# A change to a kernel

A Trainium2 kernel in raw Bass. Each change is traced through the code before it is run; then its result is given, and at the end why.

## The inputs

From the reference program:

~~~python
D_MODEL = 1024
BATCH = 1
SEQ = 256
DEPTH = 2
DEC_BATCH = 8
DEC_SEQ = 8
PAST_LEN = 2048
PAGE_SIZE = 128
N_META = 16
SSD_EXPAND = 2
D_INNER = SSD_EXPAND * D_MODEL
HEAD_DIM = 64
N_HEADS = D_INNER // HEAD_DIM
N_GROUPS = 4
D_STATE = 128
CONV_K = 4
CONV_DIM = D_INNER + 2 * N_GROUPS * D_STATE
CHUNK = 128
POOL_WINDOWS = (2, 4, 8, 16)
N_POOL_GROUPS = 4
POOL_DIM = D_MODEL
POOL_GROUP_DIM = POOL_DIM // N_POOL_GROUPS
MAX_WIN = 16
D_FF = ((8 * D_MODEL // 3 + 127) // 128) * 128
IN_COLS = D_INNER + CONV_DIM + N_HEADS + POOL_DIM + 2 * D_MODEL
EPS = 1e-6
kernel_name = 'hybrid_ssd_pool_macaron_decode_step'
~~~

The reference program's inputs, by name, type and shape:

~~~text
x_prompt: float32 [1, 256, 1024]
x_sample: float32 [8, 8, 1024]
state_ssm: float32 [2, 8, 32, 64, 128]
state_conv: float32 [2, 8, 3, 3072]
state_pool: float32 [2, 8, 15, 1024]
meta_tokens: float32 [16, 1024]
ln_ffn1_pre: float32 [2, 1024]
ln_ffn1_post: float32 [2, 1024]
ffn1_w_in: float32 [2, 1024, 5632]
ffn1_w_out: float32 [2, 2816, 1024]
ln_mix_pre: float32 [2, 1024]
ln_mix_post: float32 [2, 1024]
w_in: float32 [2, 1024, 8224]
conv_w: float32 [2, 4, 3072]
conv_b: float32 [2, 3072]
dt_bias: float32 [2, 32]
a_log: float32 [2, 32]
d_skip: float32 [2, 32]
ssd_norm: float32 [2, 2048]
w_ssd_branch: float32 [2, 2048, 1024]
pool_w: float32 [2, 4, 256, 256]
pool_scale: float32 [2, 1024]
w_pool_branch: float32 [2, 1024, 1024]
w_out: float32 [2, 1024, 1024]
ln_ffn2_pre: float32 [2, 1024]
ln_ffn2_post: float32 [2, 1024]
ffn2_w_in: float32 [2, 1024, 5632]
ffn2_w_out: float32 [2, 2816, 1024]
~~~

## The kernel

This version passes the check below. Parts that the changes do not touch are left out, as marked.

~~~python
from contextlib import ExitStack
import concourse.bass as bass
from concourse import mybir
from concourse.alu_op_type import AluOpType as ALU
ACT = mybir.ActivationFunctionType
F32 = mybir.dt.float32
F32R = mybir.dt.float32r
P = 128
D_MODEL, D_FF, D_INNER, DEPTH = 1024, 2816, 2048, 2
N_HEADS, HEAD_DIM, N_GROUPS, D_STATE = 32, 64, 4, 128
SEQS, STEPS, N_META, SEQ = 8, 8, 16, 256
CONV_K, MAX_WIN = 4, 16
EPS = 1e-6
KD, KF, KI = D_MODEL // P, D_FF // P, D_INNER // P
SAMPLE = SEQS * STEPS
T = SAMPLE + N_META + SEQ
CHUNKS = [(0, SAMPLE + N_META), (SAMPLE + N_META, P), (SAMPLE + N_META + P, P)]
TOUT = SAMPLE + SEQ
OUT_CHUNKS = [(0, P), (P, P), (2 * P, TOUT - 2 * P)]
NXBC = KI + 2 * N_GROUPS
HIST = CONV_K - 1
CSTRIDE = STEPS + HIST
CW = SEQS * CSTRIDE + HIST + N_META + SEQ
CP = SEQS * CSTRIDE
PHIST = MAX_WIN - 1
PSTRIDE = STEPS + PHIST
PW = SEQS * PSTRIDE + PHIST + N_META + SEQ
PP = SEQS * PSTRIDE
CKEEP = HIST * (SEQS + 1)
PKEEP = PHIST * (SEQS + 1)
UT = 8
RING = 4
OUT_UNITS = 3
AHEAD = 2
G_F1A, G_F1B, G_MA, G_MB, G_F2A, G_F2B = (KD * i for i in range(6))
G_SSD = 6 * KD
G_D = G_SSD + KI
G_PS = G_D + KI
G_CB = G_PS + KD
G_CW = G_CB + NXBC
G_DTB = G_CW + CONV_K * NXBC
G_AL = G_DTB + N_HEADS
NPAR = G_AL + N_HEADS
C_ID = 0
# ... lines 45 to 48 left out
C_ONE = C_LAT0 + P
C_META = C_ONE + P
C_SEL = C_META + P
C_BLK = C_SEL + N_HEADS
C_CNT = C_BLK + SEQS
NCON = C_CNT + 4 * PHIST
N_G = 2 * (2 * KF + KD) + 1 + 2 * N_GROUPS + 2 * KI + 3 * KD + KD + 2 * KD + KD
N_A = 3 * KD
N_B = 2 * KF + KI + 3 * KD
N_HI = N_A + N_B
N_VAL = 2 * KF + KI + 5 * KD
N_GATE = 2 * KF + KI + 2 * KD
N_SQ = 3 * KD + 3 * KD + KI
N_SUM = 3 * KD
N_XSUM = 3 * (KD - 1)
N_STAT = 7
N_PBT = 2
ST_F1A, ST_F1B, ST_MA, ST_Y, ST_MB, ST_F2A, ST_F2B = range(N_STAT)
V_F1, V_X1, V_Y = KD, KD + KF, 2 * KD + KF
V_U = V_Y + KI
V_MG, V_X2, V_F2 = V_U + KD, V_U + 2 * KD, V_U + 3 * KD
H_F1, H_X1, H_Y = KD, KD + KF, 2 * KD + KF
H_U = H_Y + KI
# ... lines 72 to 74 left out
MASKED = -30000.0
PW_UNITS = (2, 1, 1)
PHASES = {
# ... lines 78 to 81 left out
U0, M0 = {}, {}
UNITS = N_M = 0
for _name, (_u, _m) in PHASES.items():
    U0[_name], M0[_name] = UNITS, N_M
    UNITS, N_M = UNITS + _u, N_M + _m
assert N_M == N_G and UNITS % RING == 0 and SEQS == UT
def z_at(t, last):
    return 2 * t + (1 if last else 2)
def slot_of(phase, n):
    return (U0[phase] + n) % RING
def z_bank(last):
    return SB_BANK if last else Z_BANK
TILES_PER_GROUP = KI // N_GROUPS
XS_BANK, Z_BANK = 1, 0
CB_BANK = [(g + 2) % N_GROUPS for g in range(N_GROUPS)]
U_BANK, GATE_BANK, SB_BANK = 1, 2, 3
SO = SEQS * P + P
DK = 3 * N_HEADS
def without_meta(L, stat):
    return L == DEPTH - 1 and stat in (ST_F2A, ST_F2B)
def width(L, stat):
    return TOUT if without_meta(L, stat) else T
def rep(ap, n, at):
    v = ap.unsqueeze(at)
    shape = list(v.shape)
    shape[at] = n
    return v.broadcast_to(shape)
def seqs(ap, stride):
    return ap.rearrange("p (b s) -> p b s", s=stride)
def build(nc, x_in, wts, par_in, con_in, own_dram, cst_in, pst_in, ssm_in, y_out, ssm_out, conv_out, pool_out):
    with ExitStack() as ctx:
        def sb(name, shape, dt=F32):
            return ctx.enter_context(nc.sbuf_tensor(name, shape, dt))
        def sem(name):
            return ctx.enter_context(nc.semaphore(name))
# ... lines 117 to 123 left out
        ahi = sb("ahi", [P, KD, T], F32R)
        alo = sb("alo", [P, KD, T], F32R)
# ... lines 126 to 129 left out
        bc = sb("bc", [P, 2 * N_GROUPS, T])
# ... lines 131 to 142 left out
        tb_at = -(-nc.sbuf_base // align) * align
        t_b = sb("t_b", [P, RING, T])
        sq = sb("sq", [P, RING, T])
        xp = sb("xp", [P, CW])
        cst = sb("cst", [P, NXBC, SEQS * HIST])
        cso = sb("cso", [P, 2, CKEEP])
        ea = sb("ea", [P, N_HEADS])
        ss = sb("ss", [P, T], F32R)
        lst = sb("lst", [P, T], F32R)
        dec = sb("dec", [P, 2 * DK + SEQS * N_HEADS])
        rx = sb("rx", [P, 2, T], F32R)
        ztile = sb("ztile", [P, P])
        st = sb("st", [P, SEQS * P])
        eab = sb("eab", [P, 2, T])
        class Carve:
            def __init__(self, ap):
                self.ap, self.at = ap, 0
            def take(self, *shape, rows=P):
                n = 1
                for d in shape:
                    n *= d
                v = self.ap[0:rows, self.at:self.at + n]
                self.at += n
                if len(shape) > 1:
                    names = "abc"[:len(shape)]
                    v = v.rearrange(f"p ({' '.join(names)}) -> p {' '.join(names)}", **dict(zip(names, shape)))
                return v
        def flat(t):
            return t[:, :, :].rearrange("p a b -> p (a b)")
        c = Carve(flat(fo))
        cb = c.take(N_GROUPS, T)
        pst = c.take(2, P)
# ... lines 175 to 200 left out
        gb = [ctx.enter_context(nc.psum_tensor(f"gb{i}", [P, 512], F32)) for i in range(RING)]
        kb = [ctx.enter_context(nc.psum_tensor(f"kb{i}", [P, 512], F32)) for i in range(4)]
# ... lines 203 to 225 left out
        consts = sem("constants_ready")
        cv_in = sem("conv_sum_ready")
        xbc_done = sem("xbc_tile_ready")
# ... lines 229 to 242 left out
        l_full = sem("log_l_ready")
        l_exp = sem("l_ready")
        e_exp = sem("decay_per_channel_ready")
        st_dec = sem("states_decayed")
        xt_full = sem("x_transposed")
        xd_done = sem("xdt_ready")
        b_ready = sem("group_b_in_place")
        bm_ready = sem("group_b_apart")
        m_done = sem("masked_cb_ready")
        cs_full = sem("chunk_states_ready")
        p_done = sem("states_chained")
        yi_full = sem("intra_products_ready")
        y_full = sem("y_products_ready")
        y_read = sem("y_products_read")
        su_full = sem("sample_update_ready")
        so_done = sem("new_states_ready")
        so_free = sem("new_states_stored")
        st_landed = sem("states_landed")
        s_ph = sem("pool_history_landed")
        xp_in = sem("conv_input_in_place")
        hist_in = sem("conv_history_in_place")
        cso_done = sem("conv_rows_staged")
        cso_free = [sem(f"conv_rows_stored{i}") for i in range(2)]
        pso_done = sem("pool_rows_staged")
        pso_free = sem("pool_rows_stored")
        s_out = sem("y_stored")
        def cc(c, n=P, rows=P):
            return con[0:rows, c:c + n]
        def held(L, stat):
            return (fo, x) if without_meta(L, stat) else (x, fo)
        def tri(c):
            return (C_TRI0 if c == 0 else C_TRI1)
        block = ctx.enter_context(nc.Block())
        @block.sync
        def _(sp_):
            def unit(u, slot):
                sp_.wait_ge(w_rawfree, u + 1)
                sp_.dma_start(wraw[:, slot, :], wts[u, :, :]).then_inc(w_landed[slot], 16)
            def units(L, u0, u1):
                with sp_.Fori(u0 // RING, u1 // RING) as i:
                    for s in range(RING):
                        unit(L * UNITS + RING * i + s, s)
# ... lines 285 to 293 left out
        def _(pool):
            pool.sem_inc(w_rawfree, RING)
            def lo(u, s):
                pool.wait_ge(w_hi, u + 1)
                pool.tensor_tensor(wlo[:, s, :], wraw[:, s, :], whi[:, s, :].bitcast(F32), ALU.subtract).then_inc(w_lo, 1)
                pool.wait_ge(w_lo, u + 1)
                pool.sem_inc(w_rawfree, 1)
            def ahead(L, u):
                lo(L * UNITS + u + AHEAD, (u + AHEAD) % RING)
            def run(L, u0, u1):
                n = (u1 - u0) // RING
                with pool.Fori(0, n) as i:
                    for s in range(RING):
                        lo(L * UNITS + u0 + AHEAD + RING * i + s, (u0 + AHEAD + s) % RING)
                for u in range(u0 + n * RING, u1):
                    ahead(L, u)
            def sum_x(L, u, n, s0):
                w = width(L, (ST_F1A, ST_MA, ST_F2A)[n])
                ahead(L, u)
                ahead(L, u + 1)
                for k in range(1, KD):
                    pool.wait_ge(sq_done, L * N_SQ + s0 + k + 1)
                    if k == 1:
                        pool.tensor_tensor(acc[:, 0:w], sq[:, 0, 0:w], sq[:, 1, 0:w], ALU.add).then_inc(x_sum, 1)
                    else:
                        pool.wait_ge(x_sum, L * N_XSUM + n * (KD - 1) + k - 1)
                        pool.tensor_tensor(acc[:, 0:w], acc[:, 0:w], sq[:, k % RING, 0:w], ALU.add).then_inc(x_sum, 1)
            def ssd_step(L, t, q, last):
                u = U0["ssd"] + 2 * t
                if not last:
                    lo(L * UNITS + u + 1 + AHEAD, slot_of("ssd", 2 * q + 1 + AHEAD))
                pool.wait_ge(dec_done, L + 1)
                pool.wait_ge(st_landed, 16 * (L * KI + t) + 16)
                pool.wait_ge(so_free, 16 * (L * KI + t) + 16)
                ds_ = dec[:, 2 * DK:].rearrange("p (b h) -> p b h", b=SEQS)[:, :, bass.ds(2 * t, 2)]
                pool.tensor_tensor(so[:, 0:SEQS * P].rearrange("p (b h d) -> p b h d", b=SEQS, h=2),
                                   st[:, :].rearrange("p (b h d) -> p b h d", b=SEQS, h=2), rep(ds_, HEAD_DIM, 3), ALU.mult).then_inc(st_dec, 1)
                lo(L * UNITS + U0["ssd"] + z_at(t, last) + AHEAD, slot_of("ssd", z_at(q + 2, last) + AHEAD))
            for s in range(AHEAD):
                lo(s, s)
            for L in range(DEPTH):
                sum_x(L, 0, 0, 0)
                if L == 0:
                    pool.wait_ge(s_con, 32)
                    pool.tensor_copy(maskr[:, :], own_in[:, 0:2 * P])
                    pool.tensor_copy(identr[:, :], cc(C_ID))
                    pool.tensor_copy(halfr[0:HEAD_DIM, :], own_in[0:HEAD_DIM, 2 * P:4 * P]).then_inc(consts, 1)
                run(L, 2, U0["dt"])
                sum_x(L, U0["dt"], 1, S_X1)
# ... lines 343 to 352 left out
        def _(act):
            act.sem_inc(xbc_done, 1)
            def load_x(half):
                k = slice(KD // 2 * half, KD // 2 * (half + 1))
                act.dma_start(x[:, k, :], x_in[:, k, :]).then_inc(s_x[half], 16)
            load_x(0)
            act.dma_start(par[:, :, :], par_in).then_inc(s_x[0], 16)
            def split(u, slot):
                act.wait_ge(w_free, u + 1)
                act.activation(whi[:, slot, :], wraw[:, slot, :], ACT.Copy).then_inc(w_hi, 1)
            def ahead(L, phase, n, step=0):
                slot = slot_of(phase, n + AHEAD)
                u = L * UNITS + step + (U0[phase] + n + AHEAD)
                at = L * (UNITS // RING * 16) + step * (16 // RING) + (U0[phase] + n + AHEAD - slot) * (16 // RING) + 16
                act.wait_ge(w_landed[slot], at)
                split(u, slot)
            def root(L, n):
                act.wait_ge(stat_full, L * N_STAT + n + 1)
                e = 1 if n in (ST_F1B, ST_F2B) else 0
                scale = (4.0 if e else 1.0) / (D_INNER if n == ST_Y else D_MODEL)
                act.activation(rtok[:, 0, :], kb[1][:, 0:3], ACT.Sqrt, bias=eps[:, e:e + 1], scale=scale).then_inc(sd_done, 1)
            def fourth_unit(L, phase, full):
                n = 1 + AHEAD
                u, slot = L * UNITS + U0[phase] + n, slot_of(phase, n)
                act.wait_ge(w_landed[slot], L * (UNITS // RING * 16) + (U0[phase] + n - slot) * (16 // RING) + 16)
                act.wait_ge(g_full, full)
                act.activation(whi[:, slot, :], wraw[:, slot, :], ACT.Copy).then_inc(w_hi, 1)
            def split_x(L, gain, n, v0, phase):
                w = width(L, (ST_F1A, ST_MA, ST_F2A)[n])
# ... lines 382 to 384 left out
                for k in range(KD):
                    act.wait_ge(val_in, L * N_VAL + v0 + k + 1)
                    act.activation(ahi[:, k, 0:w], xb[:, k, 0:w], ACT.Copy, scale=par[:, L, gain + k:gain + k + 1]).then_inc(hi_done, 1)
                    if k >= RING:
                        act.wait_ge(x_sum, L * N_XSUM + n * (KD - 1) + max(1, k - RING))
# ... lines 390 to 392 left out
            def ffn_in(L, ph_, v0):
                m0 = M0[ph_]
                w = width(L, ST_F2A if ph_ == "f2i" else ST_F1A)
                def group(i, early=None, done=0):
                    for q in range(2):
                        if early is None and done <= 2 * q:
                            ahead(L, ph_, 2 * q, RING * i)
                        act.wait_ge(g_out, L * N_G + m0 + RING * i + 2 * q + 1 + RING)
                        act.activation(t_b[:, 2 * q, 0:w], t_a[:, 2 * q, 0:w], ACT.Silu).then_inc(gate_done, 1)
                        if early is None:
                            ahead(L, ph_, 2 * q + 1, RING * i)
                        elif q == 0:
                            ahead(L, ph_, early)
                        act.wait_ge(val_in, L * N_VAL + v0 + 2 * i + q + 1)
                        act.activation(bhi[:, 2 * i + q, 0:w], t_b[:, 2 * q + 1, 0:w], ACT.Copy).then_inc(hi_done, 1)
                ahead(L, ph_, 3)
                group(0, early=RING)
# ... lines 410 to 412 left out
            def out_squares(L, ph_, units, nxt):
                w = width(L, ST_F2B if ph_ == "f2o" else ST_F1B)
                for i in range(KD // RING):
                    for j in range(RING):
                        for s in range(units):
                            ahead(L, ph_, units * j + s, RING * units * i)
                        if RING * i + j == KD - 1 and nxt:
                            ahead(*nxt, 0)
                        act.wait_ge(g_full, L * N_G + M0[ph_] + RING * i + j + 1)
                        act.activation(sq[:, j, 0:w], gb[j][:, 0:w], ACT.Square).then_inc(sq_done, 1)
            def history(L, c):
                act.activation(seqs(xp[:, 0:CP], CSTRIDE)[:, :, 0:HIST], seqs(cst[:, c, :], HIST), ACT.Copy).then_inc(hist_in, 1)
            def silu_xbc(L, c, dst, pair, side, bank, more=True):
                cv = gb[bank][:, 0:CW - HIST]
                act.wait_ge(xp_in, L * NXBC + c + 1)
                act.wait_ge(cso_free[side], L * (NXBC // 2 * 16) + pair * 16 + 16)
                act.activation(seqs(cso[:, side, 0:SEQS * HIST], HIST), seqs(xp[:, 0:CP], CSTRIDE)[:, :, STEPS:CSTRIDE], ACT.Copy)
                act.activation(cso[:, side, SEQS * HIST:CKEEP], xp[:, CW - HIST:CW], ACT.Copy).then_inc(cso_done, 1)
                act.wait_ge(cso_done, L * NXBC + c + 1)
                act.dma_start(conv_out[L * NXBC + c, :, :], cso[:, side, :]).then_inc(cso_free[side], 16)
                act.wait_ge(cv_in, L * NXBC + c + 1)
                if more:
                    history(L, c + 1)
                bias = par[:, L, bass.ds(G_CB + c, 1)]
                act.activation(seqs(dst[:, 0:SAMPLE], STEPS), seqs(cv[:, 0:CP], CSTRIDE)[:, :, 0:STEPS], ACT.Silu, bias=bias)
                act.activation(dst[:, SAMPLE:T], cv[:, CP:CW - HIST], ACT.Silu, bias=bias).then_inc(xbc_done, 1)
            def head_rows(L, t):
                for h in range(2):
                    ins = act.activation(rx[:, h, :], ss[:, :].bitcast(F32), ACT.Copy, scale=con[:, bass.ds(C_SEL + 2 * t + h, 1)])
                ins.then_inc(rx_done, 1)
            def exp_l(L, t, q):
                act.wait_ge(l_full, L * KI + t + 1)
                act.activation(gb[2][:, :], gb[2][:, :], ACT.Exp)
                n0 = CHUNKS[0][1]
                act.activation(eab[:, q, :], gb[3][:, 2 * n0:2 * n0 + T], ACT.Exp).then_inc(e_exp, 1)
                act.activation(gb[3][0:n0, 0:2 * n0], gb[3][0:n0, 0:2 * n0], ACT.Exp).then_inc(l_exp, 1)
            def ssd_step(L, t, q, pair, rows, last):
                if not last:
                    ahead(L, "ssd", 1 + 2 * q, 2 * t - 2 * q)
                    exp_l(L, t + 1, 1 - q)
                    silu_xbc(L, 2 * N_GROUPS + t + 1, xs[:, 1 - q, :], pair, 1 - q, XS_BANK, rows)
                z = z_at(t, last)
                ahead(L, "ssd", z_at(q, last), 2 * t - 2 * q)
                act.wait_ge(g_out, L * N_G + M0["ssd"] + z + 1 + RING)
                zb = gb[z_bank(last)][:, 0:T]
                act.activation(zb, zb, ACT.Silu).then_inc(gate_done, 1)
                act.wait_ge(val_in, L * N_VAL + V_Y + t + 1)
                act.activation(bhi[:, t, :], zb, ACT.Copy, scale=par[:, L, bass.ds(G_SSD + t, 1)]).then_inc(hi_done, 1)
                act.activation(sq[:, 0, :], zb, ACT.Square).then_inc(sq_done, 1)
                if not last:
                    act.wait_ge(st_dec, L * KI + t + 1)
                    load_states(L, t + 1)
                if rows:
                    head_rows(L, t + 2)
                act.wait_ge(so_done, L * KI + t + 2)
                act.dma_start(ssm_out[L * KI + t, :, :], so).then_inc(so_free, 16)
            def load_states(L, t):
                act.dma_start(st[:, :], ssm_in[L * KI + t, :, :]).then_inc(st_landed, 16)
            def evict_bt(L, g):
                act.wait_ge(bt_full, L * N_GROUPS + g + 1)
                act.activation(bt[:, g, :, :].rearrange("p c n -> p (c n)"), kb[g % 2][:, 0:3 * P], ACT.Copy).then_inc(bt_free, 1)
            def evict_cb(L, g):
                act.wait_ge(cb_full, L * N_GROUPS + g + 1)
                act.activation(cb[:, g, :], kb[CB_BANK[g]][:, 0:T], ACT.Copy).then_inc(cb_free, 1)
            for s in range(AHEAD):
                act.wait_ge(w_landed[s], 16)
                split(s, s)
# ... lines 480 to 484 left out
            for L in range(DEPTH):
# ... lines 486 to 511 left out
                        act.activation(dec[:, :], kb[3][:, 0:2 * DK + SEQS * N_HEADS], ACT.Exp).then_inc(dec_done, 1)
                        exp_l(L, 0, 0)
                        evict_cb(L, 0)
                        evict_cb(L, 1)
                    silu_xbc(L, c, bc[:, c, :], c // 2, c % 2, (1 + c) % RING)
                    if c >= N_GROUPS:
                        evict_bt(L, c - N_GROUPS)
                load_states(L, 0)
                evict_cb(L, 2)
                silu_xbc(L, 2 * N_GROUPS, xs[:, 0, :], N_GROUPS, 0, XS_BANK)
                evict_cb(L, 3)
                head_rows(L, 1)
                with act.Fori(0, N_GROUPS - 1) as g:
                    for j in range(TILES_PER_GROUP):
                        ssd_step(L, TILES_PER_GROUP * g + j, j % 2, TILES_PER_GROUP // 2 * g + N_GROUPS + (j + 1) // 2, True, False)
                for j in range(TILES_PER_GROUP):
                    ssd_step(L, KI - TILES_PER_GROUP + j, j % 2, (KI - TILES_PER_GROUP) // 2 + N_GROUPS + (j + 1) // 2,
                             j < TILES_PER_GROUP - 2, j == TILES_PER_GROUP - 1)
                act.dma_start(ph, pst_in[L, :, :, :]).then_inc(s_ph, 16)
                def gate(m, first):
                    ahead(L, "mix", 0, 4 * m)
                    ahead(L, "mix", 1, 4 * m)
                    if first:
                        root(L, ST_Y)
                    ahead(L, "mix", 2, 4 * m)
                    act.wait_ge(g_out, L * N_G + M0["mix"] + 3 * m + 2 + RING)
                    act.activation(t_b[:, 0, :], t_a[:, 0, :], ACT.Sigmoid).then_inc(gate_done, 1)
                    ahead(L, "mix", 3, 4 * m)
# ... lines 540 to 542 left out
                for k in range(KD):
# ... lines 544 to 547 left out
                    act.wait_ge(val_in, L * N_VAL + V_U + k + 1)
                    act.activation(first_hi[:, k, :] if k < 2 else bhi[:, k, :], pooled[:, k, :], ACT.Copy).then_inc(hi_done, 1)
                g = 0
                for n, groups in enumerate(PW_UNITS):
# ... lines 552 to 557 left out
                with act.Fori(0, KD // 2) as i:
                    for j in range(2):
# ... lines 560 to 563 left out
                        act.wait_ge(val_in, L * N_VAL + V_MG + 2 * i + j + 1)
                        act.activation(bhi[:, 2 * i + j, :], t_b[:, 2 * j + 1, :], ACT.Copy).then_inc(hi_done, 1)
                out_squares(L, "wo", 1, (L, "f2i"))
                root(L, ST_MB)
# ... lines 568 to 577 left out
            for k in range(0, KD, 2):
                act.wait_ge(val_in, DEPTH * N_VAL + k + 2)
                act.dma_start(y_out[:, k:k + 2, SAMPLE + N_META:T], xb[:, k:k + 2, SAMPLE:TOUT]).then_inc(s_out, 16)
                act.dma_start(y_out[:, k:k + 2, 0:SAMPLE], xb[:, k:k + 2, 0:SAMPLE]).then_inc(s_out, 16)
            act.wait_ge(s_out, 16 * KD)
            for side in range(2):
                act.wait_ge(cso_free[side], 16 * (DEPTH * NXBC // 2 + 1))
            act.wait_ge(pso_free, 16 * DEPTH)
            act.wait_ge(so_free, 16 * (DEPTH * KI + 1))
        @block.vector
        def _(dve):
            dve.sem_inc(g_out, RING)
            dve.sem_inc(s_hfree, 1)
            for side in range(2):
                dve.sem_inc(cso_free[side], 16)
            dve.sem_inc(so_free, 16)
            dve.sem_inc(so_done, 1)
            dve.memset(eps[:, 0:1], EPS)
            dve.memset(eps[:, 1:2], 4 * EPS).then_inc(s_eps, 1)
            dve.memset(ztile[:, :], 0.0)
            dve.memset(xp[:, :], 0.0)
            dve.memset(halfr[HEAD_DIM:P, :].bitcast(F32), 0.0)
            dve.memset(ss[:, :].bitcast(F32), 1.0)
            dve.memset(lst[:, :].bitcast(F32), 1.0).then_inc(consts, 1)
            for half in range(2):
                dve.wait_ge(s_x[half], 16 * (2 - half))
                dve.sem_inc(val_in, KD // 2)
            def pcol(L, c):
                return par[:, L, bass.ds(c, 1)]
            def inverse_root(L, n):
                dve.wait_ge(sd_done, L * N_STAT + n + 1)
                dve.reciprocal(rtok[:, 1, :], rtok[:, 0, :]).then_inc(inv_done, 1)
            def inverse(L, n, dst=None, root=True):
                if root:
                    inverse_root(L, n)
                dve.wait_ge(inv_full, L * N_STAT + n + 1)
                if dst is not None:
                    w = width(L, n)
                    dve.tensor_copy(dst[:, 0:w], kb[0][:, 0:w])
                    dve.drain()
            def clear_acc():
                dve.memset(acc[:, :], 0.0)
                dve.drain()
            def split_tile(L, k, gain, h0):
                stat = {0: ST_F1A, H_X1: ST_MA, H_X2: ST_F2A}[h0]
                w, xb = width(L, stat), held(L, stat)[0]
                dve.wait_ge(hi_done, L * N_HI + h0 + k + 1)
                dve.scalar_tensor_tensor(alo[:, k, 0:w], xb[:, k, 0:w], pcol(L, gain + k), ahi[:, k, 0:w].bitcast(F32),
                                         ALU.mult, ALU.subtract).then_inc(a_done, 1)
            def update_x(L, gain, stat, nxt=None, ahead=0):
                xb, ob = held(L, stat)
                w = width(L, stat)
                apart = stat == ST_MB and without_meta(L, ST_F2A)
                def step_to(s):
                    return kb[2 + s % 2]
                def update(s):
                    dve.scalar_tensor_tensor(step_to(s)[:, 0:w], ob[:, s, 0:w], pcol(L, gain + s), kb[0][:, 0:w], ALU.mult, ALU.mult)
                update(0)
                dve.drain()
                for s in range(KD):
                    if apart:
                        dve.tensor_tensor(ob[:, s, 0:SAMPLE], step_to(s)[:, 0:SAMPLE], xb[:, s, 0:SAMPLE], ALU.add)
                        dve.tensor_tensor(ob[:, s, SAMPLE:TOUT], step_to(s)[:, SAMPLE + N_META:T], xb[:, s, SAMPLE + N_META:T], ALU.add).then_inc(val_in, 1)
                    else:
                        dve.tensor_tensor(xb[:, s, 0:w], step_to(s)[:, 0:w], xb[:, s, 0:w], ALU.add).then_inc(val_in, 1)
# ... lines 643 to 663 left out
            def out_tiles(L, ph_, s0):
                stat = ST_F2B if ph_ == "f2o" else ST_F1B
                w, ob = width(L, stat), held(L, stat)[1]
                clear_acc()
                with dve.Fori(0, KD // RING) as i:
                    for j in range(RING):
                        dve.wait_ge(sq_done, L * N_SQ + s0 + RING * i + j + 1)
                        dve.tensor_tensor(acc[:, 0:w], acc[:, 0:w], sq[:, j, 0:w], ALU.add).then_inc(sum_done, 1)
                        dve.tensor_copy(ob[:, RING * i + j, 0:w], gb[j][:, 0:w]).then_inc(g_out, 1)
                        dve.drain()
            def conv(L, c, m, bank):
                dve.wait_ge(g_full, L * N_G + m + 1)
                dve.wait_ge(cso_done, L * NXBC + c)
                h3 = seqs(xp[:, 0:CP], CSTRIDE)
                raw = gb[bank][:, 0:T]
                dve.tensor_tensor(h3[:, :, HIST:CSTRIDE], seqs(raw[:, 0:SAMPLE], STEPS), seqs(rpre[:, 0:SAMPLE], STEPS), ALU.mult)
                dve.tensor_tensor(xp[:, CP + HIST:CW], raw[:, SAMPLE:T], rpre[:, SAMPLE:T], ALU.mult).then_inc(g_out, 1)
                dve.drain()
                dve.sem_inc(xp_in, 1)
                dve.wait_ge(hist_in, L * NXBC + c + 1)
                n = CW - HIST
                cv = gb[bank][:, 0:n]
# ... lines 686 to 690 left out
            def group_b(g):
                n0 = CHUNKS[0][1]
                dve.tensor_copy(bcur[SAMPLE:n0, 0, :], bt[SAMPLE:n0, g, 0, :])
                dve.tensor_copy(bcur[:, 1:3, :], bt[:, g, 1:3, :]).then_inc(b_ready, 1)
            def group_b_apart(g):
                dve.tensor_tensor(bm[:, :, :], rep(bt[0:SAMPLE, g, 0, :], SEQS, 1), rep(con[0:SAMPLE, C_BLK:C_BLK + SEQS], P, 2),
                                  ALU.mult).then_inc(bm_ready, 1)
            def heads(ap, at=2):
                return rep(ap, HEAD_DIM, 3)
            def times_l(L, t, g):
                dve.wait_ge(l_exp, L * KI + t + 1)
                n0 = CHUNKS[0][1]
                l4, e4 = (v[:, :].rearrange("p (c h i) -> p c h i", c=2, h=2) for v in (lx, gb[2]))
                dve.tensor_tensor(l4, e4, rep(cb[:, g, n0:T].rearrange("p (c i) -> p c i", c=2), 2, 2), ALU.mult)
                dve.tensor_tensor(lx0[0:n0, :, :], gb[3][0:n0, 0:2 * n0].rearrange("p (h i) -> p h i", h=2),
                                  rep(cb[0:n0, g, 0:n0], 2, 1), ALU.mult).then_inc(m_done, 1)
            def times_dt(L, t):
                dve.wait_ge(xt_full, L * KI + t + 1)
                xt = kb[0][:, 0:3 * P].rearrange("p (c h d) -> p c h d", c=3, h=2)
                v = [b[:, :, :].rearrange("p c (h d) -> p c h d", h=2) for b in (xdt, xdec)]
                dve.tensor_tensor(v[0], xt, heads(dt[:, :, bass.ds(2 * t, 2)]), ALU.mult)
                dve.tensor_tensor(v[1], xt, heads(dtd[:, :, bass.ds(2 * t, 2)]), ALU.mult).then_inc(xd_done, 1)
            def ssd_step(L, t, j, g, g_next, last):
                kt, q = L * KI + t, j % 2
                if not last:
                    conv(L, 2 * N_GROUPS + t + 1, M0["ssd"] + 2 * t + 1, XS_BANK)
                dve.wait_ge(cs_full, kt + 1)
                dve.wait_ge(so_free, 16 * kt + 16)
                dve.tensor_copy(pst[:, 0, :], kb[3][:, 0:P])
                dve.drain()
                for c, dst in ((1, pst[:, 1, :]), (2, so[:, SEQS * P:SO])):
                    for h in range(2):
                        cols = slice(h * HEAD_DIM, (h + 1) * HEAD_DIM)
                        ins = dve.scalar_tensor_tensor(dst[:, cols], pst[:, c - 1, cols], dec[:, bass.ds(DK + c * N_HEADS + 2 * t + h, 1)],
                                                       kb[3][:, c * P + h * HEAD_DIM:c * P + (h + 1) * HEAD_DIM], ALU.mult, ALU.add)
                    if c == 1:
                        dve.drain()
                ins.then_inc(p_done, 1)
                dve.wait_ge(yi_full, kt + 1)
                dve.scalar_tensor_tensor(t_a[:, 0, :], xs[:, q, :], pcol(L, G_D + t), kb[0][:, 0:T], ALU.mult, ALU.add).then_inc(y_read, 1)
                dve.drain()
                if j == TILES_PER_GROUP - 1 and not last:
                    group_b(g_next)
                if j == 0:
                    group_b_apart(g)
                if not last:
                    times_l(L, t + 1, g_next)
                z = M0["ssd"] + z_at(t, last)
                dve.wait_ge(g_full, L * N_G + z + 1)
                zb, yi = gb[z_bank(last)][:, 0:T], kb[1][:, 0:T]
                dve.tensor_tensor(zb, zb, rpre[:, :], ALU.mult).then_inc(g_out, 1)
                dve.wait_ge(e_exp, kt + 1)
                dve.wait_ge(y_full, kt + 1)
                dve.tensor_tensor(yi, yi, eab[:, q, :], ALU.mult)
                dve.drain()
                dve.tensor_tensor(t_a[:, 1, :], yi, t_a[:, 0, :], ALU.add)
                dve.drain()
                dve.wait_ge(gate_done, L * N_GATE + KF + t + 1)
                dve.tensor_tensor(zb, zb, t_a[:, 1, :], ALU.mult).then_inc(val_in, 1)
                if not last:
                    times_dt(L, t + 1)
                dve.wait_ge(st_dec, kt + 1)
                dve.wait_ge(su_full, kt + 1)
                for b in range(2):
                    cols = slice(b * 4 * P, (b + 1) * 4 * P)
                    ins = dve.tensor_tensor(so[:, cols], so[:, cols], kb[2 + b][:, :], ALU.add)
                ins.then_inc(so_done, 1)
                dve.wait_ge(hi_done, L * N_HI + H_Y + t + 1)
                dve.wait_ge(sq_done, L * N_SQ + S_Y + t + 1)
                dve.tensor_tensor(acc[:, :], acc[:, :], sq[:, 0, :], ALU.add)
                dve.scalar_tensor_tensor(blo[:, t, :], zb, pcol(L, G_SSD + t), bhi[:, t, :].bitcast(F32),
                                         ALU.mult, ALU.subtract).then_inc(b_done, 1)
                dve.drain()
# ... lines 764 to 779 left out
                def dt_1():
                    dve.wait_ge(dt_full, L + 1)
                    for c in range(3):
                        cols = slice(c * N_HEADS, (c + 1) * N_HEADS)
                        dve.tensor_tensor(sp[:, 0, cols], kb[1][:, c * P:c * P + N_HEADS], par[:, L, G_DTB:G_DTB + N_HEADS], ALU.add)
                    dve.drain()
                    dve.scalar_tensor_tensor(sp[:, 1, :], sp[:, 0, :], -1.0, sp[:, 0, :], ALU.mult, ALU.max).then_inc(dt_a, 1)
                def dt_2():
                    dve.wait_ge(dt_b, L * N_PBT + 1)
                    dve.tensor_scalar(sp[:, 3, :], sp[:, 2, :], 1.0, None, ALU.add).then_inc(dt_a, 1)
                    dve.drain()
                    dve.tensor_scalar(sp[:, 5, :], sp[:, 3, :], -1.0, 1e-30, ALU.add, ALU.add)
                    dve.drain()
                    dve.reciprocal(sp[:, 1, :], sp[:, 5, :])
                    dve.drain()
# ... lines 795 to 808 left out
                def rows():
                    dve.wait_ge(cum_full, L + 1)
                    cum = kb[2]
                    dve.tensor_copy(ss[0:64, :], cum[0:64, 0:T])
                    dve.tensor_copy(lst[96:128, :], cum[96:128, 0:T])
                    dve.tensor_scalar(lst[64:96, :], cum[64:96, 0:T], -1.0, None, ALU.mult)
                    dve.drain()
                    dve.tensor_tensor(ss[32:64, :], cum[32:64, 0:T], ss[32:64, :].bitcast(F32), ALU.subtract)
                    dve.tensor_tensor(lst[96:128, :], lst[96:128, :].bitcast(F32), cum[96:128, 0:T], ALU.subtract).then_inc(ss_done, 1)
# ... lines 818 to 926 left out
        def _(pe):
            pe.sem_inc(w_free, RING - 1)
            def unit(L, u, slot, bank, hi, lo, k0, first, last, tiles=UT, w0=0, fresh=True, behind=None, n=T):
                if fresh:
                    pe.wait_ge(w_lo, L * UNITS + u + 1)
                for j in range(tiles):
                    w = slice((w0 + j) * P, (w0 + j + 1) * P)
                    xh, xl = hi[:, k0 + j, 0:n], lo[:, k0 + j, 0:n]
                    ins = pe.matmul(gb[bank][:, 0:n], whi[:, slot, w], xh, start=first and j == 0, stop=False)
                    if fresh and j == 0:
                        ins.then_inc(w_free, 1)
                    pe.matmul(gb[bank][:, 0:n], whi[:, slot, w], xl, start=False, stop=False)
                    ins = pe.matmul(gb[bank][:, 0:n], wlo[:, slot, w], xh, start=False, stop=last and j == tiles - 1)
                    if last and j == tiles - 1:
                        ins.then_inc(g_full, 1)
                    if behind:
                        behind(j)
            def room(L, m, back=RING):
                pe.wait_ge(g_out, L * N_G + m + 1 + RING - back)
            def from_a(L, u, slot, m, bank, n=T):
                room(L, m)
                unit(L, u, slot, bank, ahi, alo, 0, True, True, n=n)
            def chunks(L, n):
                return OUT_CHUNKS if without_meta(L, n) else CHUNKS
            def mean(L, n):
                if (L, n) == (0, ST_F1A):
                    pe.wait_ge(s_con, 32)
                else:
                    pe.wait_ge(consts, 2)
                for c, (c0, _) in enumerate(chunks(L, n)):
                    w = min(P, T - c0)
                    ins = pe.matmul(kb[1][0:w, c:c + 1], acc[:, c0:c0 + w], con[:, C_ONE:C_ONE + 1], start=True, stop=True)
                ins.then_inc(stat_full, 1)
            def spread(L, n):
                pe.wait_ge(inv_done, L * N_STAT + n + 1)
                for c, (c0, w) in enumerate(chunks(L, n)):
                    ins = pe.matmul(kb[0][:, c0:c0 + w], rtok[0:w, 1, c:c + 1].broadcast_to([w, P]), cc(C_ID, w, w), start=True, stop=True)
                ins.then_inc(inv_full, 1)
# ... lines 965 to 999 left out
            def ffn(L, p, a0, h0, b0, n, n_in, n_out):
# ... lines 1001 to 1004 left out
                with pe.Fori(0, KD // RING) as i:
                    for j in range(RING):
                        room(L, M0[p + "o"] + RING * i + j)
                        for s in range(OUT_UNITS):
                            c = OUT_UNITS * j + s
                            pe.wait_ge(b_done, L * N_B + b0 + min(KF, UT * (s + 1)))
                            unit(L, U0[p + "o"] + OUT_UNITS * RING * i + c, c % RING, j, bhi, blo, UT * s, s == 0, s == OUT_UNITS - 1,
                                 min(UT, KF - UT * s), n=width(L, n_out))
                pe.wait_ge(sum_done, L * N_SUM + (3 if p == "f2" else 1) * KD)
                mean(L, n_out)
                spread(L, n_out)
# ... lines 1016 to 1029 left out
            def x_token_major(L, t, q):
                pe.wait_ge(xbc_done, L * NXBC + 2 * N_GROUPS + t + 2)
                for c, (c0, n) in enumerate(CHUNKS):
                    ins = pe.transpose(kb[0][:, c * P:(c + 1) * P], xs[:, q, c0:c0 + P], cc(C_ID))
                ins.then_inc(xt_full, 1)
            def ssd_step(L, t, q, g, first, last):
                kt = L * KI + t
                n0 = CHUNKS[0][1]
                if not last:
                    pe.wait_ge(g_out, L * N_G + M0["ssd"] + 2 * t + 1 + RING)
                    pe.wait_ge(xbc_done, L * NXBC + 2 * N_GROUPS + t + 2)
                    unit(L, U0["ssd"] + 2 * t + 1, slot_of("ssd", 2 * q + 1), XS_BANK, ahi, alo, 0, True, True)
                else:
                    pe.wait_ge(g_out, L * N_G + M0["ssd"] + 2 * t + 1 + RING)
                    pe.wait_ge(m_done, kt + 1)
                    pe.wait_ge(e_exp, kt + 1)
                    unit(L, U0["ssd"] + z_at(t, last), slot_of("ssd", z_at(q + 2, last)), z_bank(last), ahi, alo, 0, True, True)
                pe.wait_ge(xd_done, kt + 1)
                pe.wait_ge(so_done, kt + 1)
                if first:
                    pe.wait_ge(b_ready, L * N_GROUPS + g + 1)
                for c in range(3):
                    ins = pe.matmul(kb[3][:, c * P:(c + 1) * P], bcur[:, c, :], xdec[:, c, :], start=True, stop=True)
                ins.then_inc(cs_full, 1)
                pe.wait_ge(m_done, kt + 1)
                for c, (c0, n) in enumerate(CHUNKS):
                    for h in range(2):
                        ch = slice(h * HEAD_DIM, (h + 1) * HEAD_DIM)
                        rhs = lx0[0:n0, h, :] if c == 0 else lx[:, ((c - 1) * 2 + h) * P:((c - 1) * 2 + h + 1) * P]
                        ins = pe.matmul(kb[0][ch, c0:c0 + n], xdt[0:n, c, ch], rhs, start=True, stop=True)
                ins.then_inc(yi_full, 1)
                if not last:
                    pe.wait_ge(e_exp, kt + 1)
                    log_l(L, t + 1)
                pe.wait_ge(b_done, L * N_B + KF + t)
                pe.wait_ge(st_landed, 16 * (L * KI + t) + 16)
                cg = N_GROUPS + g
                def from_state(b):
                    c = slice(b * STEPS, (b + 1) * STEPS)
                    pe.matmul(kb[1][:, c], st[:, b * P:(b + 1) * P], bc[:, cg, c], start=True, stop=True)
                if last:
                    for b in range(SEQS):
                        from_state(b)
                else:
                    unit(L, U0["ssd"] + z_at(t, last), slot_of("ssd", z_at(q + 2, last)), Z_BANK, ahi, alo, 0, True, True, behind=from_state)
                pe.wait_ge(p_done, kt + 1)
                for c in (1, 2):
                    c0, n = CHUNKS[c]
                    ins = pe.matmul(kb[1][:, c0:c0 + n], pst[:, c - 1, :], bc[:, cg, c0:c0 + n], start=True, stop=True)
                ins.then_inc(y_full, 1)
                if first:
                    pe.wait_ge(bm_ready, L * N_GROUPS + g + 1)
                half = SAMPLE // 2
                for b in range(SEQS // 2):
                    for r in range(2):
                        rows = slice(r * half, (r + 1) * half)
                        ins = pe.matmul(kb[2 + r][:, b * P:(b + 1) * P], bm[rows, r * SEQS // 2 + b, :], xdec[rows, 0, :], start=True, stop=True)
                ins.then_inc(su_full, 1)
                if not last:
                    pe.wait_ge(y_read, kt + 1)
                    x_token_major(L, t + 1, 1 - q)
            for L in range(DEPTH):
                ffn(L, "f1", 0, 0, 0, 0, ST_F1A, ST_F1B)
                first_units(L, "dt", KD, H_X1, 1, ST_MA)
                def from_bc(c):
                    if c >= RING:
                        pe.wait_ge(xbc_done, L * NXBC + c - RING + 2)
                    from_a(L, U0["bc"] + c, slot_of("bc", c), M0["bc"] + c, (1 + c) % RING)
                def b_token_major(g):
                    pe.wait_ge(xbc_done, L * NXBC + g + 2)
                    if g >= 2:
                        pe.wait_ge(bt_free, L * N_GROUPS + g - 1)
                    for c, (c0, n) in enumerate(CHUNKS):
                        ins = pe.transpose(kb[g % 2][:, c * P:(c + 1) * P], bc[:, g, c0:c0 + P], cc(C_ID))
                    ins.then_inc(bt_full, 1)
# ... lines 1105 to 1124 left out
                b_token_major(2)
                pe.wait_ge(xbc_done, L * NXBC + 2 * N_GROUPS - RING + 2)
                from_a(L, U0["ssd"], slot_of("ssd", 0), M0["ssd"], XS_BANK)
                b_token_major(3)
                log_l(L, 0)
                for g in range(N_GROUPS):
                    pe.wait_ge(xbc_done, L * NXBC + N_GROUPS + g + 2)
                    if g == 1:
                        pe.wait_ge(dec_done, L + 1)
                    if g >= 2:
                        pe.wait_ge(bt_free, L * N_GROUPS + g + 1)
                    for c, (c0, n) in enumerate(CHUNKS):
                        ins = pe.matmul(kb[CB_BANK[g]][:, c0:c0 + n], bc[:, g, c0:c0 + P], bc[:, N_GROUPS + g, c0:c0 + n], start=True, stop=True)
                    ins.then_inc(cb_full, 1)
                pe.wait_ge(cb_free, (L + 1) * N_GROUPS)
                pe.matmul(kb[1][:, SAMPLE:CHUNKS[0][1]], ztile[:, :], bc[:, N_GROUPS, SAMPLE:CHUNKS[0][1]], start=True, stop=True)
                x_token_major(L, 0, 0)
                per = TILES_PER_GROUP
                with pe.Fori(0, N_GROUPS - 1) as g:
                    for j in range(per):
                        ssd_step(L, per * g + j, j % 2, g, j == 0, False)
                for j in range(per):
                    ssd_step(L, KI - per + j, j % 2, N_GROUPS - 1, j == 0, j == per - 1)
                def mix(k, first):
                    for n, bank in ((0, U_BANK), (1, GATE_BANK)):
                        room(L, M0["mix"] + 3 * k + n, 3)
                        unit(L, U0["mix"] + 4 * k + n, slot_of("mix", n), bank, ahi, alo, 0, True, True)
                    if first:
                        pe.wait_ge(b_done, L * N_B + KF + KI)
                        mean(L, ST_Y)
                    room(L, M0["mix"] + 3 * k + 2, 3)
                    for n in range(2):
                        unit(L, U0["mix"] + 4 * k + 2 + n, slot_of("mix", 2 + n), SB_BANK, bhi, blo, UT * n, n == 0, n == 1)
                        if first and n == 0:
                            spread(L, ST_Y)
# ... lines 1160 to 1181 left out
                        def last_tile(k):
                            if s == 0 and k == KD - 2:
                                pe.wait_ge(b_done, L * N_B + KF + KI + 3 * KD)
# ... lines 1185 to 1190 left out
def kernel(**inputs):
# ... lines 1192 to 1195 left out
    def tiles(w):
        d, k, m = w.shape
        return w.reshape(d, k // P, P, m // P, P).transpose(0, 1, 3, 2, 4)
# ... lines 1199 to 1235 left out
    def cols(v, n):
        return v.reshape(DEPTH, n, P).transpose(2, 0, 1)
    def conv_order(v):
        return np.concatenate([v[..., D_INNER:], v[..., :D_INNER]], axis=-1)
# ... lines 1240 to 1254 left out
    before = ar[:, None] <= ar[None, :]
# ... lines 1256 to 1287 left out
    aps = [nc.dram_tensor(k, v.shape, F32, kind="ExternalInput").ap() for k, v in arrays.items()]
    aps += [nc.dram_tensor(k, s, F32, kind="ExternalOutput").ap() for k, s in outs.items()]
# ... lines 1290 to 1301 left out
~~~

## The check

Each version is built for the chip and then run in the instruction-level simulator with its race detector on. The run must end, and the outputs must be finite and agree with the reference within bounds. A version can fail by a data race, a semaphore race, a deadlock, NaN or inf, wrong values, a read of memory that it has not written, or a refusal by the build. The simulator fills memory that was never written with NaN and refuses most reads of bytes that still belong to an earlier tile. The race detector takes semaphore waits and drains, with what follows from them, as order. Queue order serves between TensorE's matmuls and transposes, except in the row-tile case below; on another engine it does not order a compute instruction's write after an earlier compute instruction's read, whatever the distance. It also counts as data races, when nothing orders them, two engines on one PSUM bank and 32-partition quadrant, reads included; two matmuls from different row tiles of one tiling mode into one bank and quadrant; and two Pool instructions in which different Q7 cores both read or both write the same 16 partitions, the cores being counted from each operand's start partition. A wait on an engine's compute instruction covers its earlier compute instructions. Most reads of SBUF or PSUM bytes last written under another tensor's name are refused, padding included.

## Change 1, to the kernel above

~~~diff
--- before.py
+++ after.py
@@ -152,6 +152,8 @@
         dec = sb("dec", [P, 2 * DK + SEQS * N_HEADS])
         rx = sb("rx", [P, 2, T], F32R)
         ztile = sb("ztile", [P, P])
+        cm = sb("cm", [P, SEQS // 2, 2, 2 * STEPS])
+        ysb = sb("ysb", [P, P])
         st = sb("st", [P, SEQS * P])
         eab = sb("eab", [P, 2, T])
         class Carve:
@@ -252,6 +254,9 @@
         cs_full = sem("chunk_states_ready")
         p_done = sem("states_chained")
         yi_full = sem("intra_products_ready")
+        cm_ready = sem("group_c_apart")
+        ys_full = sem("state_products_ready")
+        ys_done = sem("state_products_evicted")
         y_full = sem("y_products_ready")
         y_read = sem("y_products_read")
         su_full = sem("sample_update_ready")
@@ -446,16 +451,30 @@
                 n0 = CHUNKS[0][1]
                 act.activation(eab[:, q, :], gb[3][:, 2 * n0:2 * n0 + T], ACT.Exp).then_inc(e_exp, 1)
                 act.activation(gb[3][0:n0, 0:2 * n0], gb[3][0:n0, 0:2 * n0], ACT.Exp).then_inc(l_exp, 1)
-            def ssd_step(L, t, q, pair, rows, last):
+            def group_c_apart(L, g):
+                act.wait_ge(consts, 2)
+                act.wait_ge(xbc_done, L * NXBC + N_GROUPS + g + 2)
+                c = bc[:, N_GROUPS + g, 0:SAMPLE].rearrange("p (a r i) -> p a r i", a=SEQS // 2, r=2)
+                for r in range(2):
+                    ins = act.activation(cm[:, :, r, r * STEPS:(r + 1) * STEPS], c[:, :, r, :], ACT.Copy)
+                ins.then_inc(cm_ready, 1)
+            def evict_ys(L, t):
+                act.wait_ge(ys_full, L * KI + t + 1)
+                act.activation(ysb[:, :], kb[2][:, 0:P], ACT.Copy).then_inc(ys_done, 1)
+            def ssd_step(L, t, q, pair, rows, last, g_next=None):
                 if not last:
                     ahead(L, "ssd", 1 + 2 * q, 2 * t - 2 * q)
                     exp_l(L, t + 1, 1 - q)
                     silu_xbc(L, 2 * N_GROUPS + t + 1, xs[:, 1 - q, :], pair, 1 - q, XS_BANK, rows)
                 z = z_at(t, last)
                 ahead(L, "ssd", z_at(q, last), 2 * t - 2 * q)
+                if not last:
+                    evict_ys(L, t)
                 act.wait_ge(g_out, L * N_G + M0["ssd"] + z + 1 + RING)
                 zb = gb[z_bank(last)][:, 0:T]
                 act.activation(zb, zb, ACT.Silu).then_inc(gate_done, 1)
+                if last:
+                    evict_ys(L, t)
                 act.wait_ge(val_in, L * N_VAL + V_Y + t + 1)
                 act.activation(bhi[:, t, :], zb, ACT.Copy, scale=par[:, L, bass.ds(G_SSD + t, 1)]).then_inc(hi_done, 1)
                 act.activation(sq[:, 0, :], zb, ACT.Square).then_inc(sq_done, 1)
@@ -464,6 +483,8 @@
                     load_states(L, t + 1)
                 if rows:
                     head_rows(L, t + 2)
+                if g_next is not None:
+                    group_c_apart(L, g_next)
                 act.wait_ge(so_done, L * KI + t + 2)
                 act.dma_start(ssm_out[L * KI + t, :, :], so).then_inc(so_free, 16)
             def load_states(L, t):
@@ -521,9 +542,11 @@
                 silu_xbc(L, 2 * N_GROUPS, xs[:, 0, :], N_GROUPS, 0, XS_BANK)
                 evict_cb(L, 3)
                 head_rows(L, 1)
+                group_c_apart(L, 0)
                 with act.Fori(0, N_GROUPS - 1) as g:
                     for j in range(TILES_PER_GROUP):
-                        ssd_step(L, TILES_PER_GROUP * g + j, j % 2, TILES_PER_GROUP // 2 * g + N_GROUPS + (j + 1) // 2, True, False)
+                        ssd_step(L, TILES_PER_GROUP * g + j, j % 2, TILES_PER_GROUP // 2 * g + N_GROUPS + (j + 1) // 2, True, False,
+                                 g + 1 if j == TILES_PER_GROUP - 1 else None)
                 for j in range(TILES_PER_GROUP):
                     ssd_step(L, KI - TILES_PER_GROUP + j, j % 2, (KI - TILES_PER_GROUP) // 2 + N_GROUPS + (j + 1) // 2,
                              j < TILES_PER_GROUP - 2, j == TILES_PER_GROUP - 1)
@@ -595,6 +618,7 @@
             dve.memset(eps[:, 0:1], EPS)
             dve.memset(eps[:, 1:2], 4 * EPS).then_inc(s_eps, 1)
             dve.memset(ztile[:, :], 0.0)
+            dve.memset(cm[:, :, :, :], 0.0)
             dve.memset(xp[:, :], 0.0)
             dve.memset(halfr[HEAD_DIM:P, :].bitcast(F32), 0.0)
             dve.memset(ss[:, :].bitcast(F32), 1.0)
@@ -1064,19 +1088,23 @@
                 pe.wait_ge(b_done, L * N_B + KF + t)
                 pe.wait_ge(st_landed, 16 * (L * KI + t) + 16)
                 cg = N_GROUPS + g
-                def from_state(b):
-                    c = slice(b * STEPS, (b + 1) * STEPS)
-                    pe.matmul(kb[1][:, c], st[:, b * P:(b + 1) * P], bc[:, cg, c], start=True, stop=True)
-                if last:
-                    for b in range(SEQS):
-                        from_state(b)
-                else:
-                    unit(L, U0["ssd"] + z_at(t, last), slot_of("ssd", z_at(q + 2, last)), Z_BANK, ahi, alo, 0, True, True, behind=from_state)
+                if not last:
+                    unit(L, U0["ssd"] + z_at(t, last), slot_of("ssd", z_at(q + 2, last)), Z_BANK, ahi, alo, 0, True, True)
+                if first:
+                    pe.wait_ge(cm_ready, L * N_GROUPS + g + 1)
+                for r in range(2):
+                    for a in range(SEQS // 2):
+                        b = 2 * a + r
+                        ins = pe.matmul(kb[2][32 * a:32 * a + 2 * STEPS, 0:P], cm[:, a, r, :], st[:, b * P:(b + 1) * P],
+                                        start=r == 0, stop=r == 1)
+                ins.then_inc(ys_full, 1)
                 pe.wait_ge(p_done, kt + 1)
                 for c in (1, 2):
                     c0, n = CHUNKS[c]
-                    ins = pe.matmul(kb[1][:, c0:c0 + n], pst[:, c - 1, :], bc[:, cg, c0:c0 + n], start=True, stop=True)
-                ins.then_inc(y_full, 1)
+                    pe.matmul(kb[1][:, c0:c0 + n], pst[:, c - 1, :], bc[:, cg, c0:c0 + n], start=True, stop=True)
+                pe.wait_ge(ys_done, kt + 1)
+                of_token = cc(C_ID).rearrange("p (a r) -> p a r", a=SEQS // 2)[:, :, 0:2 * STEPS]
+                pe.matmul(kb[1][:, 0:SAMPLE], ysb[:, :], of_token, start=True, stop=True).then_inc(y_full, 1)
                 if first:
                     pe.wait_ge(bm_ready, L * N_GROUPS + g + 1)
                 half = SAMPLE // 2
~~~

### Trace

1. Hunks in order:
 - SBUF: `cm` [P, 4, 2, 16] and `ysb` [P, P], F32, 512 B per partition each.
 - Semaphores `cm_ready`, `ys_full`, `ys_done`.
 - ScalarE: `group_c_apart` (reads `bc`, writes `cm`) and `evict_ys` (reads `kb[2]`, writes `ysb`). `ssd_step` gains `g_next` and two eviction sites.
 - ScalarE: `group_c_apart` is called for group `g_next`, and for group 0 before the loop; the loop passes `g + 1` at j = 3.
 - VectorE: memset of `cm`.
 - TensorE: `from_state` and `behind=` are removed. Eight matmuls go to `kb[2]`, and one selecting matmul goes from `ysb` to `kb[1][:, 0:64]`, which now carries `y_full`.

2. Arithmetic. Is the transposed route the same sum? The old column `b*8+i` of `kb[1]` was st_b.T @ C. The new row is `32*a + 8*r + i` with b = 2a + r, holding C.T @ st_b. For r = 0, `cm[:, a, 0, 0:8]` holds C and columns 8..15 are zero; for r = 1 the halves swap. For a = 1, r = 1: b = 3, C columns 24..31, row 32+8+i. `c[:, :, r, :]` with `a=4, r=2` over 64 columns gives column 16a + 8r + i = 8b + i, which agrees. `of_token` takes identity columns 32a..32a+15, so output column 16a + 8r + i selects row 32a + 8r + i. For b = 7 that is rows 104..111 into columns 56..63. The values agree.

3. Accumulation. `start=r == 0` runs over all four a before r = 1. Does one start clear another group's bits? The Trainium skill's PSUM page says the clear covers the bank and only the 32-partition quadrants written. Each a owns its quadrant (starts 0, 32, 64, 96), so r = 1 adds onto that quadrant's own r = 0 result. The zero half adds nothing to the other sequence.

4. `evict_ys` reads `kb[2][:, 0:P]`, all 128 partitions, yet the matmuls write only rows 0..15 of each quadrant. Are rows 16..31 unwritten or NaN? At t = 0, `CB_BANK[0]` = 2, and the group 0 product writes `kb[2][:, c0:c0+n]` with a 128-column stationary operand: columns 0..79, 80..207 and 208..335, every partition. From t = 1 on, the sample update left `kb[2][:, b*P:(b+1)*P]` on all partitions, since `bm[rows, ..., :]` has 128 columns. A start clears bits, not data. The stale rows are finite, under the same tensor name, and meet exact identity zeros. No NaN enters.

5. Reuse of `kb[2]`. Before the eight matmuls, TensorE has passed `pe.wait_ge(so_done, kt + 1)`. With the initial 1, that means the addition of step kt-1, which reads `kb[2]`, is complete; for kt = 0, `cb_free` 4 covers the `evict_cb` read. For kt = 16, 17 means all 16 steps of layer 0. After `ys_full`, the next `kb[2]` write is the sample update, behind `pe.wait_ge(ys_done, kt + 1)`, so ScalarE's read never meets a TensorE write. VectorE's `so` addition follows `su_full`, later still. The bank has one user at a time.

6. `cm`. VectorE's memset comes before the `lst` memset that increments `consts`; Pool supplies the other increment, so 2 is the total and the wait covers both. ScalarE then writes. For group g+1 it does so at t = 4g+3, after `evict_ys(L, t)` waited `ys_full` for that step, hence after all reads of group g. TensorE's wait at g = 0, L = 0 is 1, at g = 3 is 4, at L = 1, g = 0 is 5; the increments number four per layer. Matching.

7. `bc` read in `group_c_apart`: c = 4+g is complete when `xbc_done` reaches c + 2 = `N_GROUPS + g + 2`, counting the initial 1. That is the value waited. Could layer 1's ScalarE write of `bc` race with this read on its own queue? `cm_ready` is on the second copy, TensorE waits it, and ScalarE later waits `ys_full`, so the read is ordered before it.

8. `ysb`. Written at t, read by the matmul carrying `y_full`; the write at t+1 waits `ys_full` of t+1, incremented by a later TensorE instruction, so that read and the older write are both ordered before it. Its bytes are whole before the first read.

9. Waits lost with `from_state`: none sat inside it. `b_done` at KF + t still protects `kb[1]` from the previous step's VectorE reads, and `st_landed` still precedes the `st` reads. Is `load_states(t+1)` still behind those reads? ScalarE waits `ys_full` and then `val_in`, which VectorE raises after `y_full`. Pool's read remains behind `st_dec`. Meta columns 64..79 of `kb[1]` are not written by the new matmul, so they stay zero times `eab`.

10. Cycle test, middle step t = 5. ScalarE reaches `evict_ys` after `exp_l(6)`, `silu_xbc` for tile 6 and `ahead` for unit 14. TensorE raises `ys_full` after `log_l(6)`, `b_done` of step 4, `st_landed`, and unit 12. Unit 12 was split in step 4, its low part by Pool in step 4. `ahead` for unit 14 needs `w_free` at `U0["ssd"]` + 15 in layer 0: `U0["ssd"]` + 12 units started over the initial 3, that is units up to 11 of the phase counting, before unit 12. VectorE's `p_done` needs `so_free` and `cs_full` only, neither behind this eviction. `times_l(6)` needs `l_exp`, already issued. No ring forms.

11. Last step t = 15. ScalarE waits `g_out` first; VectorE gives it before its `y_full` wait. TensorE's z unit ran at the top of the step. `evict_ys` follows, then `ys_done`, then `y_full`. It ends. The previous `so_done` wait at the tail is unchanged.

12. Legality. Matmul outputs start at 0/32/64/96, K = 128 throughout, so there is one row tile; ysb and identity are F32 in SBUF. The moving operand `[P, 4, 16]` against output `[P, 64]` has equal element counts; the Trainium skill does not say how the builder compares the shapes. Partition comes from dim 0 and later dims stay inside the row. SBUF grows 1 KiB; the total is partly hidden and cannot be formed. `log_l` and part of `conv` are hidden and their handshakes are untouched.

13. Weighing. The riskiest new access is the full-bank read of `kb[2]` with half its rows stale, closed by the earlier 128-partition writes and the identity zeros; its reuse is closed by `pe.wait_ge(ys_done, kt + 1)`. What stays open is space and the 3-D moving operand. The forecast is that it passes.

Verdict before the run: it passes the check (chance of passing: 80 in 100).

### Result

The version passed the check. It also gave the right result on a Trainium2 chip.

## Why change 1 passed

A near version failed with a data race:

~~~text
PsumBankConflict: PSUM bank conflict (core 0): Activation READ(kb1) and the earlier PE WRITE(kb1) both use PSUM bank 5, partitions 0-31, and nothing orders them: the earlier instruction is PE instruction #1974 and engine Activation is only synchronized with PE instructions through #1972.
Prior Instruction I-8741 :  PE Matmult out=[dt.float32@kb1_set+208:[[512, 128], [1, 128]]] in=[dt.float32@bc_set:R[PE_tmp_8739][[2688, 128], [1, 128]], dt.float32@fo_set+1472:[[2688, 128], [1, 128]]] start_tensor_calc=True stop_tensor_calc=True tile_size=(128, 128) tile_position=(0, 0) 
[cut]
~~~

From that version to this one:

~~~diff
--- before.py
+++ after.py
@@ -461,5 +461,5 @@
             def evict_ys(L, t):
                 act.wait_ge(ys_full, L * KI + t + 1)
-                act.activation(ysb[:, :], kb[1][:, T:T + P], ACT.Copy).then_inc(ys_done, 1)
+                act.activation(ysb[:, :], kb[2][:, 0:P], ACT.Copy).then_inc(ys_done, 1)
             def ssd_step(L, t, q, pair, rows, last, g_next=None):
                 if not last:
@@ -1096,5 +1096,5 @@
                     for a in range(SEQS // 2):
                         b = 2 * a + r
-                        ins = pe.matmul(kb[1][32 * a:32 * a + 2 * STEPS, T:T + P], cm[:, a, r, :], st[:, b * P:(b + 1) * P],
+                        ins = pe.matmul(kb[2][32 * a:32 * a + 2 * STEPS, 0:P], cm[:, a, r, :], st[:, b * P:(b + 1) * P],
                                         start=r == 0, stop=r == 1)
                 ins.then_inc(ys_full, 1)
@@ -1166,5 +1166,4 @@
                     ins.then_inc(cb_full, 1)
                 pe.wait_ge(cb_free, (L + 1) * N_GROUPS)
-                pe.matmul(kb[1][:, T:T + P], ztile[:, :], cc(C_ID), start=True, stop=True)
                 pe.matmul(kb[1][:, SAMPLE:CHUNKS[0][1]], ztile[:, :], bc[:, N_GROUPS, SAMPLE:CHUNKS[0][1]], start=True, stop=True)
                 x_token_major(L, 0, 0)
~~~

The place most easily broken is the eviction of the eight state products. ScalarE reads them after `ys_full`, and TensorE goes on without waiting for that read. Between `ys_full` and `pe.wait_ge(ys_done, kt + 1)` it needs only `p_done`, a VectorE semaphore, before it writes `kb[1][:, c0:c0+n]` for c = 1 and 2.

In the passing version the products lie in `kb[2]`, and ScalarE reads `kb[2][:, 0:P]`. TensorE's next write to that bank is the sample update, behind the `ys_done` wait. `pe.wait_ge(so_done, kt + 1)` orders the products after VectorE's earlier read of the bank.

The near version kept the products in `kb[1][:, T:T + P]`, columns 336 to 463. The columns were disjoint from the c = 2 write, but the bank was the same. The message names that write: output `kb1_set+208`, the start of `CHUNKS[2]`, PE instruction #1974. ScalarE was synchronized only through #1972, likely the last of the eight, which carries `ys_full`. The reading instruction is cut off; `evict_ys` is likely.

The deciding rule, in the message and on the PSUM page: two engines on one bank and 32-partition quadrant conflict when nothing orders them, by the page whatever the columns. The near version on a chip: not run.

The trace in hindsight. Step 5 decided it: one user of `kb[2]` at a time, with the sample update behind `ys_done`.

Step 10 is false in "`p_done` needs `so_free` and `cs_full` only": in a non-last step `conv` comes first on VectorE and waits for `g_full`, `cso_done` and `hist_in`. For t = 5 none of these lies behind `evict_ys`, so no ring follows. `conv` is partly left out.

Step 13 is false in "full-bank read of `kb[2]`": `kb[2][:, 0:P]` is 128 of 512 columns, on all partitions.

The pass settles the open doubts on SBUF space and on whether the build takes the three-dimensional moving operand.

To carry over. When a ScalarE eviction is added between TensorE writes, follow TensorE from the increment that releases the read to its wait for the read's completion, and check that nothing it writes in between lies in the same PSUM bank and quadrant, even at other columns.
